# A change to a kernel

A Trainium2 kernel in raw Bass. Each change is traced through the code before it is run; then its result is given, and at the end why.

## The inputs

From the reference program:

~~~python
D_MODEL = 1024
BATCH = 1
SEQ = 512
DEPTH = 2
DEC_BATCH = 8
DEC_SEQ = 1
PAST_LEN = 4096
PAGE_SIZE = 128
N_EVEN = (DEPTH + 1) // 2
N_ODD = DEPTH // 2
D_A = D_MODEL // 2
D_B = D_MODEL // 2
N_HEADS = 8
HEAD_DIM = D_A // N_HEADS
N_KV_HEADS = 2
Q_PER_KV = N_HEADS // N_KV_HEADS
IDX_HEADS = 8
IDX_DIM = 64
TOPK_MAX = 256
Q_BLOCK = 128
N_BUCKETS = 32
REL_MAX_EXACT = N_BUCKETS // 2
REL_MAX_DIST = 128
RG_BLOCKS = 8
RG_BLOCK = D_B // RG_BLOCKS
RG_CONV = 4
RG_C = 8.0
D_C = D_MODEL
CHUNK = 128
C_GROUPS = 8
C_GROUP_DIM = D_C // C_GROUPS
D_FF = 256 * ((8 * D_MODEL // 3 + 255) // 256)
FFN_CONV = 3
EPS = 1e-6
AB_SPLITS = (N_HEADS * HEAD_DIM, N_KV_HEADS * HEAD_DIM, N_KV_HEADS * HEAD_DIM,
             IDX_HEADS * IDX_DIM, IDX_DIM, IDX_HEADS, D_B, D_B)
P_AB = sum(AB_SPLITS)
kernel_name = 'hybrid_dsa_rglru_gmlp_step'
~~~

The reference program's inputs, by name, type and shape:

~~~text
x_prompt: float32 [1, 512, 1024]
x_sample: float32 [8, 1, 1024]
cache_k: float32 [1, 320, 128, 2, 64]
cache_v: float32 [1, 320, 128, 2, 64]
cache_idx_k: float32 [1, 320, 128, 64]
state_rglru_h: float32 [1, 8, 512]
state_rglru_conv: float32 [1, 8, 3, 512]
state_ffn_conv: float32 [2, 8, 2, 2816]
page_table: int32 [8, 32]
norm_mix: float32 [2, 1024]
norm_ffn: float32 [2, 1024]
norm_final: float32 [1024]
rel_bias: float32 [32, 8]
w_in_ab: float32 [1, 1024, 2376]
w_out_ab: float32 [1, 1024, 1024]
rg_conv_w: float32 [1, 4, 512]
rg_conv_b: float32 [1, 512]
rg_wa: float32 [1, 8, 64, 64]
rg_ba: float32 [1, 512]
rg_wx: float32 [1, 8, 64, 64]
rg_bx: float32 [1, 512]
rg_lambda: float32 [1, 512]
w_in_c: float32 [1, 1024, 2048]
b_in_c: float32 [1, 2048]
sgu_norm: float32 [1, 1024]
sgu_w: float32 [1, 8, 128, 128]
sgu_b: float32 [1, 8, 128]
w_out_c: float32 [1, 1024, 1024]
ffn_w_up: float32 [2, 1024, 5632]
ffn_conv_w: float32 [2, 3, 2816]
ffn_conv_b: float32 [2, 2816]
ffn_w_down: float32 [2, 2816, 1024]
~~~

## The kernel

This version passes the check below. Parts that the changes do not touch are left out, as marked.

~~~python
import math
from contextlib import ExitStack
import numpy as np
import concourse.bass as bass
from concourse import mybir
ACT = mybir.ActivationFunctionType
ALU = mybir.AluOpType
AX = mybir.AxisListType
F32 = mybir.dt.float32
F32R = mybir.dt.float32r
BF16 = mybir.dt.bfloat16
I32 = mybir.dt.int32
P = 128
D = 1024
KT_D = D // P
SEQ, DEC = 512, 8
T = SEQ + DEC
HT = T // 2
EPS = 1e-6
D_FF = 2816
NF = D_FF // P
SLAB = 8 * 256
STAGES = [("in_ab", 10, 1), ("out_ab", 4, 1), ("in_c", 8, 1), ("out_c", 4, 1)]
S0, G0 = {}, {}
_s = _g = 0
for _n, _groups, _per in STAGES:
    S0[_n], G0[_n] = _s, _g
    _s += _groups * _per
    _g += _groups
# ... lines 30 to 36 stand in the diff
    down = lambda c: [("down", layer, c, half) for half in range(2)]
    return up(0, 10) + down(0) + up(10, NF) + down(1) + down(2)
DS = steps_of(0) + steps_of(1)
NDS = len(DS)
def names_of(d):
    return ("K0", "K1") if DS[d][0] == "up" else PRODUCTS
UNITS = [(d, name) for d in range(NDS) for name in names_of(d)]
FIRST = [UNITS.index((d, names_of(d)[0])) for d in range(NDS)]
PER_LAYER = len(UNITS) // 2
TURN = FIRST[DS.index(("up", 0, 20, 0))]
def unit_of(d, name):
    return FIRST[d] + names_of(d).index(name)
def ring_slot(n):
    m = n % PER_LAYER
    return m % 4 if m < TURN else (m + 2) % 4
def slot_before(n):
    earlier = [m for m in range(n - n % PER_LAYER, n) if ring_slot(m) == ring_slot(n)]
    return earlier[-1] if earlier else None
def high_at(n):
    m = n % PER_LAYER
    if TURN - 4 <= m < TURN:
        return {TURN - 2: (n + 2,), TURN - 1: (n + 2, n + 3, n + 4)}.get(m, ())
    return (n + 4,) if m + 4 < PER_LAYER else ()
def low_at(n):
    m = n % PER_LAYER
    if TURN - 4 <= m < TURN:
        return {TURN - 4: (n + 3,), TURN - 2: (n + 2,), TURN - 1: (n + 2, n + 3)}.get(m, ())
    return (n + 3,) if m + 3 < PER_LAYER else ()
def evacuations():
    out, n = {}, 0
    for d in range(NDS):
        for name in ("gate", "u") if DS[d][0] == "up" else PRODUCTS:
            n += 1
            out[d, name] = n
    return out
EV = evacuations()
def bank_of(d, name):
    kind, layer, a, half = DS[d]
    if kind == "up":
        return 4 * (a % 2) + {"gate": 0, "u": 2}[name]
    return {"P2": 2, "Q5": 4, "Q3": 4}.get(name, 6 * (half % 2))
def banks_free():
    last, out = {}, {}
    for d in range(NDS):
        up = DS[d][0] == "up"
        for name in ("gate", "u") if up else PRODUCTS:
            b = bank_of(d, name)
            if up or name in ("P1", "P2", "Q5"):
                out[d, name] = last.get(b, 0)
            last[b] = EV[d, name]
    return out
BANKS = banks_free()
def blocks_of(d):
    return tuple(2 * (DS[d][2] % 2) + i for i in range(2)) if DS[d][0] == "up" else (0, 1, 2, 3)
# ... lines 91 to 98 left out
DOWN = [d for d in range(NDS) if DS[d][0] == "down"]
FFN_END = [DS.index(("down", layer, 2, 1)) for layer in range(2)]
def width(d):
    return 512 if DS[d][0] == "up" else P * CHUNKS[DS[d][2]][1]
# ... lines 103 to 114 left out
def vec_columns():
    at, out = 0, {}
    for name, n in (("norm_mix", 16), ("norm_ffn", 16), ("norm_final", 8), ("b_in", 16), ("sgu_norm", 8),
                    ("rg_w", 16), ("rg_b", 4), ("rg_ba", 4), ("rg_bx", 4), ("rg_lam", 4),
                    ("ffn_w", 2 * 3 * NF), ("ffn_b", 2 * NF), ("row_mod4", 1), ("slot", 2), ("even", 2), ("new0", 1),
# ... lines 120 to 127 left out
    def link(self, ins):
        ins.then_inc(self.sem, 1)
        self.n += 1
        self.eng.wait_ge(self.sem, self.base + self.n)
# ... lines 132 to 138 left out
def build_step(nc, ins, outs):
# ... lines 140 to 142 left out
    with ExitStack() as ctx:
# ... lines 144 to 155 left out
        o_tmp = o_h + 2 * NF * T * 4
# ... lines 157 to 177 left out
        fs = at("fs", [P, 7, HT], F32, o_tmp + 6528)
# ... lines 179 to 182 left out
        st = at("st", [P, NF, DEC, 2], F32, o_st)
        ost = at("ost", [P, NF, 2 + 2 * DEC], F32, o_st + 1408)
# ... lines 185 to 322 left out
        h_ready = sem("h_ready")
        conv_done, gel_done, st_in, gbuf_free = sem("conv_done"), sem("gel_done"), sem("st_in"), sem("gbuf_free")
# ... lines 325 to 343 left out
        sc_mm, sc_free, sc_all = sem("sc_mm"), sem("sc_free"), sem("sc_all")
# ... lines 345 to 365 left out
        sig_done, th_done, ex_done, e_done, sqrt_done = (sem("sig_done"), sem("th_done"), sem("ex_done"),
                                                         sem("e_done"), sem("sqrt_done"))
# ... lines 368 to 379 left out
        u_lo, U_LO = score_acc, 24
        unit_mm, UNIT_MM = idx_mm, 24
        ev_dve, EV_DVE = sc_free, 8
        t_dve, T_DVE = cmp_done, 32
        t_late, T_LATE = lg_done, 32
        hf_sum, HF_SUM = ix_done, 4
# ... lines 386 to 393 left out
        def unit_source(n):
            d, name = UNITS[n]
            if DS[d][0] == "up":
                return rawb[blocks_of(d)[0 if name == "K0" else 1]][:]
            if name in ("P6", "Q4"):
                return t2s[:, 0:2 * width(d)]
            return rawb[{"P1": 0, "Q5": 0, "P2": 1, "P7": 2, "Q3": 3}[name]][:, 0:2 * width(d)]
        def tail_of(d):
            return DS[d - 1][2] if d >= 1 and DS[d - 1][:2] == ("up", DS[d][1]) else None
# ... lines 403 to 437 left out
        def _(sp):
# ... lines 439 to 493 left out
            sp.dma_start(c_o, cst[:]).then_inc(d_out, 16)
            sp.wait_ge(qpad_done, 1)
            sp.wait_ge(lg_done, 32)
            for g in range(4):
                sp.dma_start(wor[:, g], wstream[10 + g, :, 4 * 256:].rearrange("p (k c) -> p k c", c=256)).then_inc(d_wor, 16)
            sp.wait_ge(w_hi, 12)
            sp.wait_ge(w_lo, 12)
            load(13, 1)
            def load_blocks(d):
                kind, layer, f, _ = DS[d]
                w = 2 * width(d)
                for b in blocks_of(d):
                    if kind == "up" and f < 2:
                        sp.wait_ge(w_hi, (13, 25)[layer] + f)
                        sp.wait_ge(w_lo, (13, 25)[layer] + f)
                    elif DS[d - 1][0] == "down" or kind == "up" and DS[d - 2][0] == "down":
                        e = d - 1 if DS[d - 1][0] == "down" else d - 2
                        if b == 0:
                            sp.wait_ge(u_lo, U_LO + unit_of(e, "Q5") + 1)
                        elif b == 1:
                            sp.wait_ge(t_late, T_LATE + 2 * DOWN.index(e) + 2)
                        else:
                            sp.wait_ge(u_lo, U_LO + unit_of(e, "P7" if b == 2 else "Q3") + 1)
                    else:
                        e = d - 2 if kind == "up" or b // 2 == DS[d - 2][2] % 2 else d - 1
                        sp.wait_ge(u_lo, U_LO + FIRST[e] + b % 2 + 1)
                    i = sum(len(blocks_of(e)) for e in range(d)) + blocks_of(d).index(b)
                    sp.dma_start(rawb[b][:, 0:w], wblocks[i, :, 0:w]).then_inc(blk_in[b], 16)
            load_blocks(0)
            sp.wait_ge(late_done, 1)
            sp.dma_start(st[:], ffn0[0]).then_inc(d_st, 16)
            def load_loop(first, n):
                with sp.Fori(0, n // 2) as i:
                    for r in range(2):
                        s = first + r + i * 2
                        sp.wait_ge(w_hi, s - 1)
                        sp.wait_ge(w_lo, s - 1)
                        src = wstream[bass.ds(s, 1), :, :].rearrange("a p (k c) -> p (a k) c", c=256)
                        sp.dma_start(w_raw[r][:], src).then_inc(landed[r], 16)
            for d in range(1, FFN_END[0] + 1):
                load_blocks(d)
            sp.wait_ge(gbuf_free, NF + 2)
            sp.dma_start(f_o[0], ost[:]).then_inc(d_f0, 16)
            sp.wait_ge(st_in, NF)
            sp.dma_start(st[:], ffn0[1]).then_inc(d_st, 16)
# ... lines 539 to 545 stand in the diff
                load_blocks(d)
            sp.wait_ge(gbuf_free, 2 * (NF + 2))
            sp.dma_start(f_o[1], ost[:]).then_inc(d_f0, 16)
            for k in range(KT_D):
                sp.wait_ge(y_done, k + 1)
                sp.dma_start(y_o[:, k, :], yt[:, k, :]).then_inc(d_out, 16)
            sp.wait_ge(d_f0, 32)
            sp.wait_ge(d_kvi, 48)
            sp.wait_ge(d_out, 16 * (2 + 1 + KT_D))
        @block.scalar
        def _(act):
            ch = Chain(act, astep)
            def split(s, slot, n=8):
                act.wait_ge(landed[slot], 16 * (s // 2 + 1) if isinstance(s, int) else s)
                act.activation(w_h[slot][:, 0:n, :], w_raw[slot][:, 0:n, :], ACT.Copy).then_inc(w_hi, 1)
            def squares(n, g, done):
                if n == 1:
                    dst = acc1 if g == 0 else sq1
                else:
                    dst = acc if g == 0 else sq0[g - 1] if n == 0 else sq
                return act.activation(dst[:], res[:, 2 * g:2 * g + 2, :], ACT.Square).then_inc(done, 1)
            def norm_root(n):
                act.wait_ge(stat_mm, n + 1)
                act.wait_ge(setup_v, 2)
                return act.activation(halves(norm_tile(n)[:]), stat_ps(n), ACT.Sqrt, scale=1.0 / D,
                                      bias=epsc[:]).then_inc(rms_done, 1)
            def fill_high(fill, k, source, ready, value):
                act.wait_ge(ready, value)
                act.activation(xh[:, k, :], source, ACT.Copy).then_inc(x_hi, 1)
            split(0, 0)
            act.wait_ge(d_vec, 16)
            for k in range(KT_D):
                act.wait_ge(d_x[k // 2], 16)
                act.activation(xh[:, k, :], res[:, k, :], ACT.Copy, scale=col("norm_mix", k)).then_inc(x_hi, 1)
            act.wait_ge(f_mm, 1)
            act.activation(fneg[:, 0:512], ps[0:8, 4, :], ACT.Copy, scale=-1.0).then_inc(f_ev, 1)
            act.activation(fneg[:, 512:640], ps[0:8, 5, 0:128], ACT.Copy, scale=-1.0).then_inc(f_ev, 1)
            for g in range(4):
                squares(0, g, sq_done)
            def gelu_a(g):
                act.wait_ge(a_free, g + 1)
                act.activation(gg[:, 2 * g - 16, :], gg[:, 2 * g - 16, :], ACT.Gelu_apprx_tanh)
            def gelu_of(g):
                act.wait_ge(b_free, g + 1)
                act.activation(gg[:, 2 * g - 15, :], gg[:, 2 * g - 15, :], ACT.Gelu_apprx_tanh).then_inc(gelu_b, 1)
# ... lines 591 to 705 left out
            def unit_high(n):
                d, name = UNITS[n]
                e = DOWN.index(d) if d in DOWN else None
                if name in ("P6", "Q5"):
                    act.wait_ge(t_dve, T_DVE + 2 * e + (1 if name == "Q5" else 2))
                elif name in ("P7", "Q4"):
                    act.wait_ge(t_late, T_LATE + 2 * e + (1 if name == "P7" else 2))
                else:
                    b = {"K0": blocks_of(d)[0], "K1": blocks_of(d)[1], "P1": 0, "P2": 1, "Q3": 3}[name]
                    act.wait_ge(blk_in[b], BLK_IN[b] + 16 * LOADS[d, b])
                before = slot_before(n)
                if before is None:
                    act.wait_ge(slab_done, (13, 25)[DS[d][1]] + (n % PER_LAYER) // 2)
                else:
                    act.wait_ge(unit_mm, UNIT_MM + before + 1)
                act.activation(uh[ring_slot(n)][:, 0:2 * width(d)], unit_source(n), ACT.Copy).then_inc(u_hi, 1)
            def split_next(s):
                if s in (12, 13, 24, 25):
                    for i in range(2):
                        unit_high(PER_LAYER * (s // 24) + 2 * (s % 2) + i)
                else:
                    act.wait_ge(slab_done, s + 1)
                    split(s + 2, s % 2)
            def x_tile_free(stage, k):
                if k == 7:
                    act.wait_ge(slab_done, LAST_READ[stage][0])
                else:
                    act.wait_ge(x_read, LAST_READ[stage][1] + k + 1)
            def fill_scaled(norm, fill, tiles, stage=None):
                for k in tiles:
                    if stage is not None:
                        x_tile_free(stage, k)
                    fill_high(fill, k, xn[k % 3][:], xn_done, 8 * (norm - 1 if norm < 3 else norm - 2) + k + 1)
            def group_squares(name, norm, g):
                act.wait_ge(b_free, G0[name] + g + 1)
                if g >= 2:
                    act.wait_ge(acc_done, 3 * norm + g - 1)
                squares(norm, g, a_free)
            def out_stage(name, norm, fill):
                for g in range(3):
                    split_next(S0[name] + g)
                    group_squares(name, norm, g)
                fill_scaled(norm, fill, range(6), name)
                group_squares(name, norm, 3)
                fill_scaled(norm, fill, (6, 7), name)
                split_next(S0[name] + 3)
                norm_root(norm)
# ... lines 753 to 769 stand in the diff
                if i == 4:
                    act.wait_ge(unit_mm, UNIT_MM + PER_LAYER)
                act.wait_ge(xn_done, 8 + i + 1)
                act.activation(xh[:, X_ORDER[i], :], xn[i % 3][:], ACT.Copy).then_inc(x_hi, 1)
            def ffn(layer):
                for d in range(NDS):
                    if DS[d][1] != layer:
                        continue
                    for j in range(len(names_of(d))):
                        ffn_step(d, j)
                        if d == FFN_END[layer]:
                            if j in (0, 1):
                                down_squares(layer, j, (acc if j == 0 else sq)[:], sq_pair)
# ... lines 783 to 789 stand in the diff
                    down_squares(0, 2, sq[:], sq_pair)
                    for i in (4, 5):
                        fill_in_c(i)
                    act.wait_ge(acc_done, 3 * 2 + 2)
                    down_squares(0, 3, sq[:], sq_pair)
                    for i in (6, 7):
                        fill_in_c(i)
                    act.wait_ge(unit_mm, UNIT_MM + PER_LAYER)
                    split(S0["in_c"] + 1, 1)
                    norm_root(2)
                else:
                    down_squares(1, 2, last_sq[:, 0:2, :], last_sqs)
                    down_squares(1, 3, last_sq[:, 2:4, :], last_sqs)
            split_next(10)
            act.wait_ge(x_lo, 12)
            group_squares("out_ab", 1, 0)
            keys_turned(0)
            hot_turned()
            keys_turned(1)
            split_next(11)
            group_squares("out_ab", 1, 1)
            sample_exp(0)
            keys_turned(2)
            keys_turned(3)
            weights_turned(0)
            split_next(12)
            sample_exp(1)
            group_squares("out_ab", 1, 2)
            weights_turned(1)
            for k in range(5):
                x_tile_free("out_ab", k)
                act.wait_ge(xn_done, k + 1)
                act.activation(xh[:, k, 0:SEQ], xn[k % 3][:, 0:SEQ], ACT.Copy).then_inc(x_hi, 1)
            act.wait_ge(late_done, 2)
            act.activation(xh[:, 0:5, SEQ:T], xs[:], ACT.Copy).then_inc(at64_done, 1)
            group_squares("out_ab", 1, 3)
            fill_scaled(1, FILL["up0"], range(5, KT_D), "out_ab")
            split_next(13)
            norm_root(1)
            act.wait_ge(d_out, 16 * 2)
            act.wait_ge(d_kvi, 48)
            ffn(0)
            act.dma_start(wm[:], sgu_w).then_inc(d_sgu, 16)
            act.dma_start(sb_b[:], sgu_b).then_inc(d_sgu, 16)
            act.dma_start(sw0[:], sgu_w0).then_inc(d_sgu, 16)
# ... lines 835 to 878 left out
        def _(pe):
            def use_slab(slot, parity, s, x_wait=None, middle=None, t1_free=None, read=None, order=range(KT_D)):
                pe.wait_ge(w_lo, s + 1)
                for i, k in enumerate(order):
                    if x_wait is not None:
                        pe.wait_ge(x_wait[0], x_wait[1] + i + 1)
                    if middle is not None and i == 4:
                        middle()
                    for t in range(2):
                        if t1_free is not None and i == 0 and t == 1:
# ... lines 889 to 899 left out
                    if read is not None and i < 7:
# ... lines 901 to 991 left out
            def by_tiles(s, a_ready, b_ready, beside, g, x_wait=None):
                slot = s % 2
                pe.wait_ge(w_lo, s + 1)
                for t in range(2):
                    if g >= 1:
                        pe.wait_ge(a_free if t == 0 else b_free, a_ready if t == 0 else b_ready)
                    for k in range(8):
                        if x_wait is not None and t == 0:
# ... lines 1000 to 1011 left out
                        elif t == 1 and s == S0["in_c"] + 7:
# ... lines 1013 to 1215 left out
            def out_tiles(g):
# ... lines 1217 to 1222 left out
                for step, (t, k) in enumerate(order):
# ... lines 1224 to 1226 left out
                    elif k == 0 and t == 0:
                        pe.wait_ge(half_added, g)
                    elif k == 0:
# ... lines 1230 to 1242 left out
                    elif t == 1 and g == 3:
# ... lines 1244 to 1249 left out
            def read_before(d, name):
                pe.wait_ge(ev_dve, EV_DVE + EV[d, name])
            def up_unit(d, j):
                kind, layer, f, _ = DS[d]
                n = FIRST[d] + j
                ended = (G0["in_c"], G0["out_c"] + 4)[layer]
                norm = (1, 4)[layer]
                pe.wait_ge(u_lo, U_LO + n + 1)
# ... lines 1258 to 1264 left out
                for kk in range(4):
                    k = 4 * j + kk
                    if f == 0:
                        pe.wait_ge(x_lo, 8 * FILL[f"up{layer}"] + k + 1)
                    for t in range(2):
                        if k == 0 and f >= 2:
                            pe.wait_ge(ev_dve, EV_DVE + BANKS[d, "u" if t else "gate"])
# ... lines 1272 to 1284 left out
                ins.then_inc(unit_mm, 1)
            def down_unit(d, j, name):
                kind, layer, c, half = DS[d]
                n = FIRST[d] + j
                first, pairs = CHUNKS[c]
                pe.wait_ge(u_lo, U_LO + n + 1)
                if name in ("P1", "P2", "Q5"):
                    pe.wait_ge(ev_dve, EV_DVE + BANKS[d, name])
                else:
                    read_before(d, {"P6": "P1", "P7": "P6", "Q3": "Q5", "Q4": "P7"}[name])
                for ab in range(2):
                    out = ps[:, bank_of(d, name) + ab, 0:HT]
                    for i in range(pairs):
                        if half == 0 and j == 0 and ab == 0:
                            pe.wait_ge(h_lo, (layer * NF) // 2 + first + i + 1)
# ... lines 1300 to 1302 left out
                        start = i == 0 and name in ("P1", "P2", "Q5")
# ... lines 1304 to 1306 left out
                ins.then_inc(unit_mm, 1)
            def ffn(layer):
                for d in range(NDS):
                    if DS[d][1] == layer:
                        for j, name in enumerate(names_of(d)):
                            if DS[d][0] == "up":
# ... lines 1313 to 1315 left out
            def in_c_start():
                g, e = G0["in_c"], FFN_END[0]
                read_before(e - 1, "Q4")
                read_before(e, "P2")
                def sums():
                    read_before(e, "Q3")
                    stats(2, (acc_done, 9))
                use_slab(0, 0, S0["in_c"], x_wait=(x_lo, 8 * FILL["in_c"]), order=X_ORDER, middle=sums)
                read_before(e, "Q4")
# ... lines 1325 to 1373 left out
            read_before(FFN_END[1] - 1, "Q4")
            read_before(FFN_END[1], "P2")
            read_before(FFN_END[1], "Q3")
# ... lines 1377 to 1392 left out
        def _(dve):
            ch = Chain(dve, vstep)
            tt, ts, stt = dve.tensor_tensor, dve.tensor_scalar, dve.scalar_tensor_tensor
            def split(s, slot, n=8):
                dve.wait_ge(w_hi, s + 1)
                tt(w_l[slot][:, 0:n, :], w_raw[slot][:, 0:n, :], w_h[slot][:, 0:n, :].bitcast(F32),
                   ALU.subtract).then_inc(w_lo, 1)
# ... lines 1400 to 1415 left out
            for k in range(KT_D):
                dve.wait_ge(x_hi, k + 1)
                stt(xl[:, k, :], res[:, k, :], col("norm_mix", k), xh[:, k, :].bitcast(F32), ALU.mult,
                    ALU.subtract).then_inc(x_lo, 1)
# ... lines 1420 to 1426 left out
            def evac_a(g):
# ... lines 1428 to 1431 left out
                elif g in (1, 2):
                    ins = tt(halves(qit[:, 2 * g - 2, :]), a, scale, ALU.mult)
                elif g == 3:
                    ins = tt(halves(vt[:]), a, scale, ALU.mult)
                elif g in (4, 5):
                    ins = stt(halves(qt[:, 2 * g - 8, :]), a, -0.125, scale, ALU.mult, ALU.mult)
                elif g in (6, 7):
# ... lines 1439 to 1442 left out
            def evac_b(g):
# ... lines 1444 to 1447 left out
                elif g in (1, 2):
                    ins = tt(halves(qit[:, 2 * g - 1, :]), b, scale, ALU.mult)
                elif g == 3:
                    ins = tt(halves(kt[:]), b, scale, ALU.mult)
                elif g in (4, 5):
                    ins = stt(halves(qt[:, 2 * g - 7, :]), b, -0.125, scale, ALU.mult, ALU.mult)
                elif g in (6, 7):
# ... lines 1455 to 1540 left out
            def page_terms_out():
                dve.tensor_copy(ptab[:, NK:NK + 1], col("chunk", 0))
                dve.tensor_copy(ptab[:, NK + 1:NK + 3], pgc[:, :, 0])
                tt(ptab[:, NK + 3:NK + 4], pgc[:, 0, 1:2], pgc[:, 0, 0:1], ALU.subtract)
                ch.link(tt(pgf[:, 0, 0:1], pgc[:, 1, 1:2], pgc[:, 1, 0:1], ALU.subtract))
# ... lines 1546 to 1626 left out
            def compare(rnd):
# ... lines 1628 to 1630 left out
                stt(cmpb[:], keys, zero1 if k == 0 else bis_d[(rnd - 1) % 2], threshold(k).broadcast_to((P, NK)),
                    ALU.subtract, ALU.is_ge, accum_out=cntb[:, rnd % 2:rnd % 2 + 1]).then_inc(cmp_done, 1)
# ... lines 1633 to 1671 left out
            def attention_low(blk):
                cols = slice(blk * P, (blk + 1) * P)
                dve.wait_ge(at_hi, blk + 1)
                return tt(xl[:, 4:8, cols], ps[:, 3 + 3 * (blk % 2), :].rearrange("p (j c) -> p j c", j=4),
                          xh[:, 4:8, cols].bitcast(F32), ALU.subtract).then_inc(at_ev, 1)
# ... lines 1677 to 1680 left out
            for rnd in range(32):
# ... lines 1682 to 1700 left out
                if rnd == 15:
                    found(t_hi, 0)
                    ch.link(ts(hi_k[:], hi_k[:], t_hi, 65536.0, ALU.subtract, ALU.mult))
# ... lines 1704 to 1729 left out
            ch.link(stt(inrow[:], slots[:], base1, past_end[:], ALU.is_ge, ALU.subtract))
# ... lines 1731 to 1747 left out
            def hot_buckets():
# ... lines 1749 to 1751 left out
                tt(hot_b[:], dge[:, :, 1:33], dge[:, :, 0:32], ALU.subtract).then_inc(hot_done, 1)
# ... lines 1753 to 1780 left out
            def later_sum(d, name):
                w = 2 * width(d)
                if name == "P2":
                    dve.wait_ge(t_dve, T_DVE + 2 * DOWN.index(d) + 2)
                    out, a, b = rawb[2], rawb[2], rawb[3]
                else:
                    dve.wait_ge(u_lo, U_LO + unit_of(d, "P6") + 1)
# ... lines 1788 to 1790 left out
            def unit_low(n):
                d, name = UNITS[n]
                w = 2 * width(d)
                dve.wait_ge(u_hi, U_HI + n + 1)
                tt(ul[ring_slot(n)][:, 0:w], unit_source(n), uh[ring_slot(n)][:, 0:w].bitcast(F32), ALU.subtract)\
                    .then_inc(u_lo, 1)
                if name == "P1":
                    weight_sums(d)
                elif name in ("P2", "P6") and DS[d][0] == "down":
                    later_sum(d, name)
            def split_next(s):
                if s in (12, 13, 24, 25):
                    for i in range(2 - s % 2):
                        unit_low(PER_LAYER * (s // 24) + 2 * (s % 2) + i)
                else:
                    split(s + 2, s % 2)
            def scaled(norm, fill, gains, tiles):
                for k in tiles:
                    if k >= 3:
                        dve.wait_ge(x_lo, 8 * fill + k - 2)
                    ts(xn[k % 3][:], res[:, k, :], col(gains[0], gains[1] + k), None, ALU.mult).then_inc(xn_done, 1)
            def out_stage(name, norm, fill, gains):
                for g in range(4):
                    add_group(name, g)
                    if g < 3:
                        split_next(S0[name] + g)
                    if g == 1:
                        dve.wait_ge(b_free, G0[name] + 2)
                        dve.wait_ge(x_lo, 8 * fill)
                        scaled(norm, fill, gains, (0, 1, 2))
                    if g == 3:
                        dve.wait_ge(b_free, G0[name] + 4)
                        scaled(norm, fill, gains, (6, 7))
                    if g >= 1:
                        add_squares(norm, g, a_free, G0[name] + g + 1)
                    if g == 2:
                        dve.wait_ge(b_free, G0[name] + 3)
                        scaled(norm, fill, gains, (3, 4, 5))
                split_next(S0[name] + 3)
                norm_scale(norm)
            def forms_low(layer, p):
                dve.wait_ge(h_hi, layer * NF // 2 + p + 1)
                tt(h_forms(p, 1), fs[:], h_forms(p, 0).bitcast(F32), ALU.subtract).then_inc(h_lo, 1)
            def evacuate_up(d):
                kind, layer, f, _ = DS[d]
                r, fg = f % 2, layer * NF + f
                dve.wait_ge(unit_mm, UNIT_MM + FIRST[d] + 2)
                dve.wait_ge(gbuf_free, fg + 2 + 2 * layer)
                a, u = both(bank_of(d, "gate")), both(bank_of(d, "u"))
                tt(gbuf[r][:, 2:2 + HT], a[:, 0, :], rstd[:, 0:HT], ALU.mult)
                tt(gbuf[r][:, 2 + HT:2 + SEQ], a[:, 1, 0:SEQ - HT], rstd[:, HT:SEQ], ALU.mult)
                tt(gbuf[r][:, 2 + SEQ:].rearrange("p (b c) -> p b c", c=3)[:, :, 2],
                   a[:, 1, SEQ - HT:HT], rstd[:, SEQ:T], ALU.mult).then_inc(ev_dve, 1)
# ... lines 1844 to 1849 stand in the diff
                n = GW - 2
                ch.link(ts(t1[:], gbuf[r][:, 0:n], w[0], col("ffn_b", fg), ALU.mult, ALU.add))
                ch.link(stt(t1[:], gbuf[r][:, 1:n + 1], w[1], t1[:], ALU.mult, ALU.add))
                stt(t1[:], gbuf[r][:, 2:n + 2], w[2], t1[:], ALU.mult, ALU.add).then_inc(conv_done, 1)
            def gated(d):
                kind, layer, f, _ = DS[d]
                h = fs[:, 2 * (f % 2):2 * (f % 2) + 2, :].rearrange("p h c -> p (h c)")
                dve.wait_ge(ev_dve, EV_DVE + EV[d, "u"])
# ... lines 1858 to 1863 stand in the diff
                t, h, op = {"P1": (0, 0, ALU.add), "P2": (0, 0, ALU.add), "P6": (1, 0, ALU.subtract),
                            "Q5": (1, 1, ALU.add), "P7": (1, 1, ALU.subtract), "Q3": (1, 0, ALU.add),
                            "Q4": (0, 1, ALU.add)}[name]
                r = res[:, 4 * half + t:4 * half + t + 3:2, h * HT:(h + 1) * HT]
                dve.wait_ge(ev_dve, EV_DVE + EV[d, name] - 1)
                tt(r, r, both(bank_of(d, name)), op).then_inc(ev_dve, 1)
            def fill_in_c(i):
                if i >= 3:
                    dve.wait_ge(x_lo, 8 * FILL["in_c"] + i - 2)
                ts(xn[i % 3][:], res[:, X_ORDER[i], :], col("norm_mix", 8 + X_ORDER[i]), None, ALU.mult).then_inc(xn_done, 1)
            def down_sums(layer, g):
                norm = (2, 5)[layer]
                dve.wait_ge(sq_pair, SQ_PAIR + (4 if layer else 0) + g + 1)
                if g >= 2:
                    dve.wait_ge(acc_done, 3 * norm + g - 1)
                tt(acc[:], acc[:], sq[:], ALU.add).then_inc(acc_done, 1)
            def ffn_step(d, j, name):
                kind, layer, f, _ = DS[d]
                g = tail_of(d)
                if kind == "up":
                    if j == 0:
                        if g is not None and g % 2 == 0 and tail_of(d - 1) is not None:
# ... lines 1886 to 1902 stand in the diff
                dve.wait_ge(d_st, 16 * (layer + 1))
                for d in range(NDS):
# ... lines 1905 to 1921 stand in the diff
                    dve.wait_ge(ev_dve, EV_DVE + EV[FFN_END[0], "Q4"])
                    fill_in_c(6)
                    fill_in_c(7)
                    down_sums(0, 2)
                    down_sums(0, 3)
                    split(S0["in_c"] + 1, 1)
                    norm_scale(2)
            def prompt_scaled(k):
                if k >= 3:
                    dve.wait_ge(x_lo, 8 * FILL["up0"] + k - 2)
                ts(xn[k % 3][:, 0:SEQ], res[:, k, 0:SEQ], col("norm_ffn", k), None, ALU.mult).then_inc(xn_done, 1)
            def sample_rows():
                p64 = lambda a: a.rearrange("p (b h) -> p b h", h=8)
                dve.wait_ge(pv_mm, 1)
                ch.link(tt(o1[:], p64(ps[:, 4, 0:64]),
                           vt[:, SEQ:T].rearrange("p (b a) -> p b a", a=1).broadcast_to((P, DEC, 8)), ALU.mult))
                ch.link(tt(o1[:], o1[:], p64(ps[:, 4, 64:128]), ALU.add))
                for h in range(2):
                    ins = dve.tensor_copy(at64[64 * h:64 * h + 64], o1[64 * h:64 * h + 64, :, 4 * h:4 * h + 4]
                                          .rearrange("p b j -> p j b"))
                ins.then_inc(at64_done, 1)
            def sample_sums():
                dve.wait_ge(half_added, 4)
                dve.wait_ge(late_mm, 7)
                dve.wait_ge(a_free, G0["out_ab"] + 3)
                tt(res[:, :, SEQ:T], ps[:, 4, P:P + 64].rearrange("p (k b) -> p k b", b=DEC), res[:, :, SEQ:T], ALU.add)\
                    .then_inc(late_done, 1)
                dve.wait_ge(late_done, 1)
                wide = vecs[:, VC["norm_ffn"]:VC["norm_ffn"] + 5].rearrange("p (k a) -> p k a", a=1).broadcast_to((P, 5, DEC))
                tt(xs[:], res[:, 0:5, SEQ:T], wide, ALU.mult).then_inc(late_done, 1)
                sample_squares()
                dve.wait_ge(at64_done, 2)
                tt(xl[:, 0:5, SEQ:T], xs[:], xh[:, 0:5, SEQ:T].bitcast(F32), ALU.subtract).then_inc(xs_lo, 1)
            def sample_squares():
                dve.wait_ge(acc_done, 5)
                ch.link(tt(sqs[:], res[:, 0:6, SEQ:T], res[:, 0:6, SEQ:T], ALU.mult))
                dve.tensor_reduce(acc1[:, 0, SEQ:T], sqs[:].rearrange("p k b -> p b k"), AX.X, ALU.add)
                ch.link(dve.memset(acc1[:, 1, SEQ:T], 0.0))
            attention_low(NCH - 1)
            dve.wait_ge(at_ev, NCH)
            dve.wait_ge(x_lo, 12)
            dve.memset(epsc[:], EPS).then_inc(x_lo, 4)
            for i in range(9):
                slot_row(i)
# ... lines 1966 to 2058 left out
            dve.wait_ge(ev_dve, EV_DVE + EV[FFN_END[1], "Q4"])
# ... lines 2060 to 2063 left out
        def _(pool):
            def fill_low(fill, k, source, ready, value, cols=T):
                pool.wait_ge(x_hi, 8 * fill + k + 1)
                pool.tensor_tensor(xl[:, k, 0:cols], source[:, 0:cols], xh[:, k, 0:cols].bitcast(F32), ALU.subtract)\
# ... lines 2068 to 2121 left out
            pool.wait_ge(sqrt_done, 1)
            pool.wait_ge(ix_done, 4)
            for j in range(4):
                pool.tensor_tensor(ii[:, j, :], ii[:, j, :], th[:, j, :], ALU.mult).then_inc(u_done, 1)
            pool.wait_ge(hs_done, 5)
            pool.tensor_copy(hst[:], xc[:, :, SEQ - 1:T]).then_inc(hst_done, 1)
            pool.wait_ge(gelu_b, 2)
            for j in range(4):
                pool.tensor_tensor(gg[:, j, :], gg[:, j, :], xc[:, j, :], ALU.mult).then_inc(rg_done, 1)
            pool.wait_ge(rg_done, 4)
            for k in range(4):
                fill_low(1, k, gg[:, k, :], None, 0)
            pool.wait_ge(at_tr, NCH)
            for q in range(4):
                pool.wait_ge(rows2_done, q + 1)
                for s4 in range(4):
                    i = 4 * q + s4
                    pool.indirect_dma_start(out=kv[:, q, s4, :], out_offset=None, in_=cache_kv,
                                            in_offset=bass.IndirectOffsetOnAxis(ap=row2[:, i:i + 1], axis=0)).then_inc(kv_in[q], 16)
            def up_stage(layer, fill, norm):
                for k in range(KT_D):
                    fill_low(fill, k, xn[k % 3][:], None, 0, SEQ if layer == 0 and k < 5 else T)
                pool.wait_ge(stat_mm, norm + 1)
                pool.wait_ge(d_st, 16 * (layer + 1))
                pool.wait_ge(d_out, 16 * 2)
                if layer == 1:
                    pool.wait_ge(d_f0, 16)
                for r in range(2):
                    pool.memset(gbuf[r][:, 0:2], 0.0).then_inc(gbuf_free, 1)
                for d in range(NDS):
                    if DS[d][1] == layer:
                        ffn_step(d)
            pch = Chain(pool, pstep)
            pch.n = 2
            def triples(f):
                return gbuf[f % 2][:, 2 + SEQ:].rearrange("p (b c) -> p b c", c=3)
            def states_in(layer, f):
                if f >= 2:
                    pool.wait_ge(conv_done, layer * NF + f - 1)
                    pool.wait_ge(gbuf_free, layer * (NF + 2) + f + 1)
                pool.tensor_copy(triples(f)[:, :, 0:2], st[:, f, :, :]).then_inc(st_in, 1)
            def states_out(d):
                kind, layer, f, _ = DS[d]
                pool.wait_ge(ev_dve, EV_DVE + EV[d, "gate"])
# ... lines 2166 to 2177 stand in the diff
                if kind == "up":
# ... lines 2179 to 2186 stand in the diff
                pool.tensor_tensor(xl[:, k, :], xn[i % 3][:], xh[:, k, :].bitcast(F32), ALU.subtract).then_inc(x_lo, 1)
            pool.wait_ge(d_sgu, 64)
            pool.affine_select(out=wm[:], in_=wm[:], compare_op=ALU.is_ge, fill=0.0, base=0,
                               pattern=[[0, KT_D], [1, P]], channel_multiplier=-1).then_inc(wm_done, 1)
            for k in range(KT_D):
                fill_low(4, k, ut[:, k, :], None, 0)
            up_stage(1, FILL["up1"], 4)
_OUT = [("y", (P, KT_D, T)), ("k", (P, T)), ("v", (P, T)), ("ki", (64, T)), ("h", (P, 4, 1 + DEC)),
        ("c", (P, 4, 27)), ("cv", (P, KT_D, DEC)), ("f", (2, P, NF, 2 + 2 * DEC))]
def shape_constants():
    def bucket(n):
        n = np.maximum(n, 0)
        large = 16 + (np.log(np.maximum(n, 1).astype(np.float32) / np.float32(16)) / np.float32(math.log(8.0))
                      * np.float32(16)).astype(np.int32)
        return np.where(n < 16, n, np.minimum(large, 31))
    hot = lambda n: (bucket(n)[None, :] == np.arange(32)[:, None]).astype(np.float32)
    ident = np.eye(P, dtype=np.float32)
    dist = hot(511 - np.arange(640))
    mod4 = (np.arange(P) % 4).astype(np.float32)[:, None]
    k, m = np.arange(P)[:, None], np.arange(P)[None]
    same = k // 16 == m // 16
    blocks = np.stack([same, same & (k < m)], 1).astype(np.float32)
    least = [4096.0 - int(np.argmax(bucket(np.arange(512)) >= j)) if j else 1e9 for j in range(32)] + [-1.0]
    pick15 = np.stack([k == 16 * (4 * n + m // 32) + 15 for n in range(2)], 1).reshape(P, -1).astype(np.float32)
    c = np.arange(32)[None]
    headsel = (k == 32 * (c // 8) + c % 8).astype(np.float32)
    picks = np.concatenate([pick15, headsel, np.repeat(np.array(least, np.float32)[None], P, 0)], 1)
    slots = np.repeat(np.arange(2 * P, dtype=np.float32)[None], P, 0)
    p = np.arange(P)[:, None]
    extra = np.concatenate([p, p + P, (p // 16 % 2 == 0), (p // 16 % 2 == 1), np.where(p % 32 == 0, -1.0, 0.0),
                            2.0 * P * (p % 16)], 1).astype(np.float32)
    return ident, dist, blocks, picks, slots, np.concatenate([mod4, extra], 1)
def kernel(**a):
    import concourse.bacc as bacc
    from concourse.bass_utils import run_bass_kernel_spmd as run
    a = {k: np.asarray(v) for k, v in a.items()}
    def tiles(w):
        w = w.reshape(-1, P, 256).transpose(1, 0, 2).reshape(P, -1)
        return np.concatenate([w, np.zeros((P, SLAB - w.shape[1]), w.dtype)], 1) if w.shape[1] < SLAB else w
    def slabs(w):
        return [tiles(w[:, c:c + 256]) for c in range(0, w.shape[1], 256)]
    pairs = [j + 4 * h for j in range(4) for h in range(2)]
    w = a["w_in_ab"][0]
    q, k, v, qi, ki, wi, g, xr = np.split(w, np.cumsum([512, 128, 128, 512, 64, 8, 512]).tolist(), axis=1)
# ... lines 2231 to 2236 left out
    def up(w):
        parts = [w[:, s * D_FF + f * P:s * D_FF + f * P + P] for f in range(NF) for s in range(2)]
# ... lines 2239 to 2244 left out
    def weight_blocks(d):
        kind, layer, f, half = DS[d]
        if kind == "up":
            slab = tiles(up(a["ffn_w_up"][layer])[:, 256 * f:256 * f + 256])
# ... lines 2249 to 2261 left out
    inputs = {
# ... lines 2263 to 2269 left out
        "ffn0": a["state_ffn_conv"].reshape(2, DEC, 2, NF, P).transpose(0, 4, 3, 1, 2),
# ... lines 2271 to 2284 left out
    for name, t in inputs.items():
        t = np.ascontiguousarray(t)
        arrays[f"in_{name}"] = t
        ins.append(nc.dram_tensor(f"in_{name}", t.shape, mybir.dt.from_np(t.dtype), kind="ExternalInput").ap())
    for name, shape in _OUT:
        outs.append(nc.dram_tensor(f"out_{name}", shape, F32, kind="ExternalOutput").ap())
    build_step(nc, ins, outs)
    r = run(nc, [arrays], core_ids=[0]).results[0]
    y, k, v, ki, h, c, cv, f = (r[f"out_{name}"] for name, _ in _OUT)
# ... lines 2294 to 2302 left out
~~~

## The check

Each version is built for the chip and then run in the instruction-level simulator with its race detector on. The run must end, and the outputs must be finite and agree with the reference within bounds. A version can fail by a data race, a semaphore race, a deadlock, NaN or inf, wrong values, a read of memory that it has not written, or a refusal by the build. The simulator fills memory that was never written with NaN and refuses most reads of bytes that still belong to an earlier tile. The race detector takes semaphore waits and drains, with what follows from them, as order. Queue order serves between TensorE's matmuls and transposes, except in the row-tile case below; on another engine it does not order a compute instruction's write after an earlier compute instruction's read, whatever the distance. It also counts as data races, when nothing orders them, two engines on one PSUM bank and 32-partition quadrant, reads included; two matmuls from different row tiles of one tiling mode into one bank and quadrant; and two Pool instructions in which different Q7 cores both read or both write the same 16 partitions, the cores being counted from each operand's start partition. A wait on an engine's compute instruction covers its earlier compute instructions. Most reads of SBUF or PSUM bytes last written under another tensor's name are refused, padding included.

## Change 1, to the kernel above

~~~diff
--- before.py
+++ after.py
@@ -30,7 +30,7 @@
 NSLABS = _s
 CHUNKS = [(0, 4), (4, 4), (8, 3)]
 FORM = {"P1": 0, "P7": 1, "P2": 2, "Q4": 3, "Q5": 4, "P6": 5, "Q3": 6}
-PRODUCTS = ("P1", "P2", "P6", "Q5", "P7", "Q3", "Q4")
+PRODUCTS = ("P1", "P2", "Q5", "P6", "Q3", "P7", "Q4")
 X_ORDER = (0, 1, 2, 3, 5, 7, 4, 6)
 def steps_of(layer):
     up = lambda a, b: [("up", layer, f, 0) for f in range(a, b)]
@@ -539,7 +539,7 @@
             sp.wait_ge(u_lo, U_LO + unit_of(FFN_END[0], "Q5") + 1)
             sp.wait_ge(t_late, T_LATE + 12)
             load(S0["in_c"], 0)
-            sp.wait_ge(u_lo, U_LO + unit_of(FFN_END[0], "Q3") + 1)
+            sp.wait_ge(u_lo, U_LO + unit_of(FFN_END[0], "P7") + 1)
             load(S0["in_c"] + 1, 1)
             load_loop(S0["in_c"] + 2, 6 + 4)
             for d in range(FFN_END[0] + 1, NDS):
@@ -753,17 +753,19 @@
             def ffn_step(d, j):
                 kind, layer = DS[d][:2]
                 g = tail_of(d)
-                if g is not None and j == (0 if kind == "up" else 1):
+                if g is not None and j == (0 if kind == "up" else 2):
                     act.wait_ge(conv_done, layer * NF + g + 1)
                     act.activation(t1[:], t1[:], ACT.Gelu_apprx_tanh).then_inc(gel_done, 1)
-                if g is not None and g % 2 and j == (1 if kind == "up" else 4):
+                if g is not None and g % 2 and j == (1 if kind == "up" else 5):
                     act.wait_ge(hf_sum, HF_SUM + (layer * NF + g + 1) // 2)
                     act.activation(h_forms(g // 2, 0), fs[:], ACT.Copy).then_inc(h_hi, 1)
                 for n in high_at(FIRST[d] + j):
                     unit_high(n)
             def down_squares(layer, g, dst, done):
                 d = FFN_END[layer] - 1 + g // 2
-                act.wait_ge(ev_dve, EV_DVE + EV[d, "Q4" if g % 2 else "Q3"])
+                act.wait_ge(ev_dve, EV_DVE + EV[d, "Q4" if g % 2 else "P7"])
+                if g == 0:
+                    act.wait_ge(gbuf_free, (layer + 1) * (NF + 2))
                 first = 4 * (g // 2) + 1 - g % 2
                 act.activation(dst, res[:, first:first + 3:2, :], ACT.Square).then_inc(done, 1)
             def fill_in_c(i):
@@ -783,7 +785,7 @@
                             if layer == 0 and j in (1, 2, 3, 4):
                                 fill_in_c(j - 1)
                             if layer == 0 and j == 4:
-                                act.wait_ge(unit_mm, UNIT_MM + unit_of(d, "P7") + 1)
+                                act.wait_ge(unit_mm, UNIT_MM + unit_of(d, "Q3") + 1)
                                 split(S0["in_c"], 0)
                 if layer == 0:
                     act.wait_ge(acc_done, 3 * 2 + 1)
@@ -1844,6 +1846,9 @@
                 if layer or f >= 2:
                     dve.wait_ge(h_lo, layer * NF // 2 + f // 2)
                 tt(fs[:, 2 * r:2 * r + 2, :], u, halves(rstd[:]), ALU.mult).then_inc(ev_dve, 1)
+            def convolve(d):
+                kind, layer, f, _ = DS[d]
+                r, fg = f % 2, layer * NF + f
                 dve.wait_ge(ev_dve, EV_DVE + EV[d, "gate"])
                 dve.wait_ge(st_in, fg + 1)
                 w = [col("ffn_w", (3 * layer + tap) * NF + f) for tap in range(3)]
@@ -1858,6 +1863,12 @@
                 dve.wait_ge(gel_done, layer * NF + f + 1)
                 tt(h[:, 0:SEQ], h[:, 0:SEQ], t1[:, 0:SEQ], ALU.mult)
                 tt(h[:, SEQ:T], h[:, SEQ:T], t1[:, SEQ + 2:GW - 2:3], ALU.mult).then_inc(h_ready, 1)
+            def form_sums(layer, f):
+                dve.wait_ge(h_ready, layer * NF + f + 1)
+                ch.link(tt(fs[:, 4, :], fs[:, 1, :], fs[:, 3, :], ALU.subtract))
+                tt(fs[:, 1, :], fs[:, 0, :], fs[:, 1, :], ALU.subtract)
+                ch.link(tt(fs[:, 5, :], fs[:, 4, :], fs[:, 0, :], ALU.subtract))
+                tt(fs[:, 6, :], fs[:, 2, :], fs[:, 5, :], ALU.add).then_inc(hf_sum, 1)
             def add_product(d, j, name):
                 half = DS[d][3]
                 dve.wait_ge(unit_mm, UNIT_MM + FIRST[d] + j + 1)
@@ -1886,17 +1897,24 @@
                             forms_low(layer, (g - 1) // 2)
                         if g is not None:
                             evacuate_up(d - 1)
+                            convolve(d - 1)
                     if j == 1 and g is not None:
                         gated(d - 1)
-                elif g is not None:
+                        if g % 2:
+                            form_sums(layer, g)
+                for n in low_at(FIRST[d] + j):
+                    unit_low(n)
+                if kind == "down" and g is not None:
                     if j == 0:
                         evacuate_up(d - 1)
-                    if j == 2:
+                    if j == 1:
+                        convolve(d - 1)
+                    if j == 3:
                         gated(d - 1)
-                    if j == 5:
+                    if j == 4:
+                        form_sums(layer, g)
+                    if j == 6:
                         forms_low(layer, g // 2)
-                for n in low_at(FIRST[d] + j):
-                    unit_low(n)
                 if kind == "down":
                     add_product(d, j, name)
             def ffn(layer):
@@ -1905,17 +1923,17 @@
                     if DS[d][1] != layer:
                         continue
                     for j, name in enumerate(names_of(d)):
-                        if d == FFN_END[layer] and layer == 0 and j in (0, 1):
+                        if d == FFN_END[layer] and layer == 0 and j in (0, 1, 3):
                             dve.wait_ge(ev_dve, EV_DVE + EV[d - 1, "Q4"])
-                            fill_in_c(2 * j)
-                            fill_in_c(2 * j + 1)
+                            for i in {0: (0, 1), 1: (2,), 3: (3,)}[j]:
+                                fill_in_c(i)
                         ffn_step(d, j, name)
                         if d == FFN_END[layer]:
                             if j == 3:
                                 down_sums(layer, 1)
                             if layer == 0 and j == 5:
                                 split(S0["in_c"], 0)
-                                dve.wait_ge(ev_dve, EV_DVE + EV[d, "Q3"])
+                                dve.wait_ge(ev_dve, EV_DVE + EV[d, "P7"])
                                 fill_in_c(4)
                                 fill_in_c(5)
                 if layer == 0:
@@ -2166,12 +2184,6 @@
                 pool.wait_ge(st_in, layer * NF + f + 1)
                 pool.tensor_copy(ost[:, f, 0:2], gbuf[f % 2][:, SEQ:SEQ + 2])
                 pool.tensor_copy(ost[:, f, 2:].rearrange("p (b c) -> p b c", c=2), triples(f)[:, :, 1:3]).then_inc(gbuf_free, 1)
-            def form_sums(layer, f):
-                pool.wait_ge(h_ready, layer * NF + f + 1)
-                pch.link(pool.tensor_tensor(fs[:, 4, :], fs[:, 1, :], fs[:, 3, :], ALU.subtract))
-                pool.tensor_tensor(fs[:, 1, :], fs[:, 0, :], fs[:, 1, :], ALU.subtract)
-                pch.link(pool.tensor_tensor(fs[:, 5, :], fs[:, 4, :], fs[:, 0, :], ALU.subtract))
-                pool.tensor_tensor(fs[:, 6, :], fs[:, 2, :], fs[:, 5, :], ALU.add).then_inc(hf_sum, 1)
             def ffn_step(d):
                 kind, layer, f, _ = DS[d]
                 g = tail_of(d)
@@ -2179,8 +2191,6 @@
                     states_in(layer, f)
                 if g is not None:
                     states_out(d - 1)
-                if g is not None and g % 2:
-                    form_sums(layer, g)
             up_stage(0, FILL["up0"], 1)
             for i, k in enumerate(X_ORDER):
                 pool.wait_ge(x_hi, 8 * FILL["in_c"] + i + 1)
~~~

### Trace

1. Hunks, in order.
- `PRODUCTS` becomes P1, P2, Q5, P6, Q3, P7, Q4. This moves `UNITS`, `EV`, `BANKS` and `unit_of`.
- SP: the load of `in_c`+1 waits for P7's `u_lo`, not Q3's.
- ACT `ffn_step`: in down steps the gelu moves from j=1 to 2 and the form copy from 4 to 5. `down_squares` waits on P7 instead of Q3, and g==0 also waits on `gbuf_free`. The `in_c` split waits on Q3's `unit_mm`.
- DVE: `evacuate_up` is cut in two, giving `convolve`. `form_sums` arrives from Pool (`fs`, `h_ready`, `hf_sum`, `vstep`). `unit_low` precedes the tail work in down steps, and tail work sits at j=0,1,3,4,6. `fill_in_c` is spread over j=0,1,3.
- Pool: loses `form_sums` and its call.

2. PSUM order. `down_unit` puts P1, P6, P7, Q4 in bank 0 (half 0) or 6 (half 1), P2 in bank 2, and Q5, Q3 in bank 4. `read_before` maps P6→P1, P7→P6, Q3→Q5, Q4→P7, and every predecessor is still earlier in the new tuple. The accumulation sequence within each bank is unchanged, as are the units that start a group (P1, P2, Q5). For the first down step, after up f=9, Q5's bank 4 was last held by f=9's gate, and `BANKS` gives that `EV`. DVE evacuates it at j=0, so PE's Q5 can go. In half 1, P1 uses bank 6, last held by f=9's u; Q5 waits for half 0's Q3. PE and DVE never meet on a bank unordered here.

3. `ev_dve` as a count. Waits on EV[d,name] need DVE to increment in `evacuations()` order. In a down step, `evacuate_up(d - 1)` at j=0 precedes `add_product`, and products follow `names_of(d)`, built from the same tuple. `add_product` waits EV-1 before each in-place add on `res`, so adds stay serial. The counts agree.

4. Which add completes a row group? Tiles with t=1 get P6 and Q3 on column half 0, Q5 and P7 on half 1. The last is now P7 (j=5). `down_squares` even g and `fill_in_c(4)`, (5), i.e. tiles 5 and 7, wait on P7. Tiles with t=0 still end at Q4. Closed.

5. Weight forms. `unit_source` gives Q5 `rawb[0]`, P6 and Q4 `t2s`, P7 `rawb[2]`, Q3 `rawb[3]`. High Q5 waits the first `t_dve`, P6 the second, P7 the first `t_late`, Q4 the second. `later_sum` for P6 waits P6's own `u_lo` before it replaces `t2s`; P6's high copy was read before `u_hi`, so both readers are done. Could `later_sum` at P6 read `rawb[0]`, which SP now releases at the earlier Q5? Its operand lines are left out; the release of `rawb[1]` on the second `t_late` points at block 1. No printed line shows a read of block 0.

6. Block release. `load_blocks` waits Q5 for b=0, `t_late` for 1, P7 for 2, Q3 for 3. `rawb[3]` is read by P2's `later_sum`, before Q3's low. For `in_c`+1, P7's `u_lo` is the later of the two and covers Q3. The swap is needed and present. The ACT split's wait is `unit_of(d,"Q3")+1` = FIRST+5, the same number as P7 gave formerly, so the ring slots freed are the same.

7. Deadlock in a down step with g=9.
- DVE j=0: low of FIRST+3 (P6) needs ACT's high issued in the preceding step, which needs `t_dve` from P1's low three units earlier; then evacuation and P1's add.
- j=1: low FIRST+4, whose high was issued at ACT j=0 after P1's `unit_mm`; then `convolve`.
- ACT j=2: gelu waits that `conv_done`, then high FIRST+6 waits `t_late` from P6's low (DVE j=0) and Q5's `unit_mm`.
- DVE j=2: low FIRST+5, from ACT j=1; no dependence on the gelu.
- DVE j=3: low FIRST+6, then `gated` on `gel_done`. Everything was issued by ACT j=2.
- DVE j=4: low FIRST+7 (next P1) needs block 0, released by Q5's low and loaded; then `form_sums`. `rawb[2]` was released by P7's low at j=2.
- ACT j=5: waits `hf_sum`, copies, then high FIRST+9. DVE j=5 needs only FIRST+8 (ACT j=4).
- DVE j=6: low FIRST+9, then `forms_low` on `h_hi`. No cycle. g=21 is the same shape.

8. Up steps, g odd. DVE j=0 convolves and ACT's gelu follows; DVE j=1 runs `gated` and `form_sums`, then low FIRST+4, whose high ACT issued at j=0. ACT j=1 waits `hf_sum`. At the TURN steps (up 19, g=18) no sums are made, and the gelu's `conv_done` precedes the low. No cycle.

9. `form_sums` on DVE. The Trainium skill's VectorE page says consecutive DVE operations are not safe read-after-write without a semaphore. `dve.wait_ge(h_ready, ...)` covers `gated`. The first `ch.link` completes the read of `fs[:,1]` before it is overwritten. The second link completes `fs[:,1]` and `fs[:,5]` before `fs[:,6]` reads 5. The last increment of `hf_sum` covers all. Slots 4 to 6 of the earlier pair were read by ACT's copy and `forms_low`; `evacuate_up` waits `h_lo` f//2 before the next pair starts, which follows both. All operands are fp32 SBUF on 128 partitions, legal for VectorE.

10. `hf_sum` reuses `ix_done` from base 4, with a new incrementing engine. Can DVE's increment stand in for an `ix_done` one? Pool's `pool.wait_ge(ix_done, 4)` precedes `states_in`; `convolve` waits `st_in`, and `form_sums` follows. So the first DVE increment comes after four were observed.

11. `convolve` split off. It recomputes `r`, `fg`, waits for the gate evacuation and `st_in`. Writing `t1` after `gated(f-1)` read it: the gate evacuation is a later DVE instruction and its wait covers earlier ones. In down steps the moved lows touch other buffers.

12. What did Pool's `form_sums` order besides itself? Its `hf_sum` came after `states_out`, so ACT and DVE learned that `gbuf` had been read. `evacuate_up` has its own `gbuf_free` wait, f=21 needing 23, through `states_out(20)`. The last read, f=21, is covered for ACT by the new wait: (layer+1)*(NF+2) = 24, then 48; two memsets plus 22 increments per layer reach exactly these. DVE's `down_sums` waits `sq_pair`, so inherits it. SP already waits 24 and 48 before `f_o`.

13. One write precedes that inheritance: `fill_in_c(0..2)` on DVE writes `xn` at END j=0,1. If `xn` shared bytes with `gbuf` it would be unordered with `states_out(21)`; the addresses are left out. `up_stage` waits `stat_mm` before its `gbuf` memsets, which suits overlap with the squares tiles, not `xn`. No printed line shows an overlap.

14. Spread fills in END. `fill_in_c(3)` at j=3 waits Pool's first low, from ACT's fill 0 at j=1, whose `xn_done` came at DVE j=0. ACT's fill 3 is at j=4, after DVE j=3. `fill_in_c(5)` needs ACT's fill 2, at j=3; fill 7 needs fill 4, after ACT's `acc_done` wait of 7, met by DVE's j=3 `down_sums`. PE's `in_c_start` releases bank 4 on Q3, still the last there. It closes.

15. Weighing: no fault follows from the printed lines. The riskiest access is ACT's square into `acc` once Pool's sums no longer order it; `act.wait_ge(gbuf_free, (layer + 1) * (NF + 2))` closes it. The remaining doubt is a data race through left-out addresses (steps 5 and 13). The forecast is a pass.

Verdict before the run: it passes the check (chance of passing: 82 in 100).

### Result

The version passed the check. It also gave the right result on a Trainium2 chip.

## Why change 1 passed

A near version failed with a data race:

~~~text
RaceCondition: Single-core race (core 0)
WRITE(acc_83) without proper synchronization with prior op READ(gbuf1_89) which is Pool instruction #144, but this WRITE is only synchronized with Pool instructions through #143.
Prior Instruction I-15617 :  PL TensorCopy wait:S[st_in]>=22 out=[dt.float32@ost_96_set+378:[[396, 128], [1, 2]]] in=[dt.float32@gbuf1_89_set+512:[[538, 128], [1, 2]]] 
Current Instruction I-1525 : ACT Activation wait:S[sc_free]>=86 out=[dt.float32@acc_83_set:[[1040, 128], [1, 1040]]] in=[dt.float32@res_49_set+520:[[4160, 128], [1040, 2], [1, 520]], 0, 1, 0] func=ActivationFunctionType.Square  update:S[th_done]++1
~~~

From that version to this one:

~~~diff
--- before.py
+++ after.py
@@ -765,4 +765,6 @@
                 d = FFN_END[layer] - 1 + g // 2
                 act.wait_ge(ev_dve, EV_DVE + EV[d, "Q4" if g % 2 else "P7"])
+                if g == 0:
+                    act.wait_ge(gbuf_free, (layer + 1) * (NF + 2))
                 first = 4 * (g // 2) + 1 - g % 2
                 act.activation(dst, res[:, first:first + 3:2, :], ACT.Square).then_inc(done, 1)
~~~

The change moves `form_sums` from Pool to DVE, so Pool no longer increments `hf_sum`. Formerly Pool ran `states_out(d - 1)` before those sums, so ACT's wait on `hf_sum` for the form copy also covered Pool's last reads of `gbuf`. With the sums on DVE, `hf_sum` no longer covers those last reads.

ACT's first square in the last step of each layer, `down_squares` with g == 0, writes `acc`. The near version's message names that pair: a WRITE of `acc_83` by the ACT Square, against the READ of `gbuf1_89` by Pool instruction #144, the TensorCopy that fills `ost`, waiting `st_in` >= 22. Since the race is between two names, `acc` and `gbuf[1]` must share bytes; the addresses are left out. ACT was synchronized only through #143.

The two lines `if g == 0:` and `act.wait_ge(gbuf_free, (layer + 1) * (NF + 2))` are the whole difference. `gbuf_free` gets 2 memset increments and NF = 22 from `states_out` per layer, so 24 and 48 come only with the last second copy; a wait on that instruction covers the earlier #144. The rule, that a wait on an engine's compute instruction covers its earlier compute instructions, comes from the check's statement; the unordered pair comes from the message.

The trace in hindsight. The forecast was right. Step 12 decided it: it saw that moving the sums takes away an order on Pool's `gbuf` reads, and that 24 and 48 restore it. Step 8 is incomplete: `TURN` is the first unit of `("up", 0, 20, 0)`, which follows up 19, so the special range `TURN - 4 <= m < TURN` holds up 18 as well as up 19. In up 18 (g=17) sums are made at j=1, but `low_at` and `high_at` give nothing at that unit, so no cycle arises there either. Steps 5 and 13 rested on left-out lines, the second operand of `later_sum` and the address of `xn`; the pass settles both for the simulator. The shared bytes of `acc` and `gbuf[1]` were not printed; the message shows them.

To carry over. When work that signals a semaphore moves to another engine, list which earlier instructions of the old engine that signal also covered, and check that each later writer of their bytes, and each later reader of the bytes they wrote, under any name, is still ordered after them by another wait or drain, or by what follows from one.
